# A change to a kernel

A Trainium2 kernel in Tile for eight cores. Each change is traced through the code before it is run; then its result is given, and at the end why.

## The inputs

From the reference program:

~~~python
D_MODEL = 1024
BATCH = 1
SEQ = 512
DEPTH = 2
N_MIXERS = 2
ATTN_PAIRS = ((128, 1), (512, 4), (2048, 16))
N_ATTN_GROUPS = len(ATTN_PAIRS)
HEADS_PER_GROUP = 8
HEAD_DIM = D_MODEL // HEADS_PER_GROUP
ATTN_WIDTH = HEADS_PER_GROUP * HEAD_DIM
QKV_WIDTH = N_ATTN_GROUPS * 3 * ATTN_WIDTH
N_ALIBI_HEADS = N_ATTN_GROUPS * HEADS_PER_GROUP
Q_BLOCK = 128
POOL_WINDOWS = (2, 4, 8, 16)
POOL_GROUPS = len(POOL_WINDOWS)
POOL_GROUP_DIM = D_MODEL // POOL_GROUPS
D_FF = ((8 * D_MODEL + 3 * 256 - 1) // (3 * 256)) * 256
N_ATTN_LAYERS = (DEPTH + 1) // 2
N_POOL_LAYERS = DEPTH // 2
RMS_EPS = 1e-6
kernel_name = "dilated_attn_pool_hybrid_trunk"
_drawn_inputs = setup_float32
def setup_float32(seed: int = 0) -> dict:
    key = jax.random.key(0)
    ks = jax.random.split(key, 13)
    f32 = jnp.float32
    nA, nP = N_ATTN_LAYERS, N_POOL_LAYERS
    return {
        "x": jax.random.normal(ks[0], (BATCH, SEQ, D_MODEL), f32),
        "attn_norm": 1.0 + 0.02 * jax.random.normal(ks[1], (nA, D_MODEL), f32),
        "w_qkv": jax.random.normal(ks[2], (nA, D_MODEL, QKV_WIDTH), f32) * D_MODEL ** -0.5,
        "w_attn_out": jax.random.normal(ks[3], (nA, ATTN_WIDTH, D_MODEL), f32) * ATTN_WIDTH ** -0.5,
        "pool_norm": 1.0 + 0.02 * jax.random.normal(ks[4], (nP, D_MODEL), f32),
        "w_pool_in": jax.random.normal(ks[5], (nP, D_MODEL, D_MODEL), f32) * D_MODEL ** -0.5,
        "w_pool_group": jax.random.normal(ks[6], (nP, POOL_GROUPS, POOL_GROUP_DIM, POOL_GROUP_DIM), f32) * POOL_GROUP_DIM ** -0.5,
        "pool_scale": 0.5 + 0.1 * jax.random.normal(ks[7], (nP, D_MODEL), f32),
        "ffn_norm": 1.0 + 0.02 * jax.random.normal(ks[8], (DEPTH, D_MODEL), f32),
        "w_ffn_gate_up": jax.random.normal(ks[9], (DEPTH, D_MODEL, 2 * D_FF), f32) * D_MODEL ** -0.5,
        "w_ffn_down": jax.random.normal(ks[10], (DEPTH, D_FF, D_MODEL), f32) * D_FF ** -0.5,
        "final_norm": 1.0 + 0.02 * jax.random.normal(ks[11], (D_MODEL,), f32),
    }
def setup_float32(seed=0):
    import zlib
    import numpy as np
    out = dict(_drawn_inputs(seed))
    spreads = {}
    factors = {'attn_norm': 4.712, 'pool_norm': 7.691, 'ffn_norm': 2.917, 'final_norm': 2.83}
    for name, (base, spread) in spreads.items():
        noise = np.random.default_rng([zlib.crc32(name.encode()), seed]).standard_normal(out[name].shape)
        drawn = base * np.exp(spread * noise) if base else spread * noise
        out[name] = __import__('jax').numpy.asarray(drawn.astype(out[name].dtype))
    for name, factor in factors.items():
        out[name] = (out[name] * factor).astype(out[name].dtype)
    return out
def setup_inputs():
    return {k: jnp.asarray(v).astype(jnp.bfloat16) for k, v in setup_float32(0).items()}
~~~

## The kernel

This version passes the check below.

~~~python
import numpy as np
import ml_dtypes
import concourse.bass as bass
import concourse.tile as tile
from concourse import mybir
BF = mybir.dt.bfloat16
F32 = mybir.dt.float32
F32R = mybir.dt.float32r
ALU = mybir.AluOpType
ACTF = mybir.ActivationFunctionType
AX = mybir.AxisListType
GROUP = [list(range(8))]
CORES = ("core_a", "core_b", "hbm")
EPS = 1e-6
ENG = mybir.EngineType
NEG = -1.0e30
def input_shard_spec():
    return {
        "w_attn_out": (None, None, CORES),
        "w_ffn_down": (None, None, CORES),
        "ffn_norm": (None, CORES),
        "pool_norm": (None, CORES),
        "pool_scale": (None, CORES),
    }
def _token_order():
    s = np.arange(128)
    return 4 * (s % 32) + s // 32
def _tables():
    bf = ml_dtypes.bfloat16
    tok = _token_order()
    c_bf = np.eye(128, dtype=np.float32).astype(bf)
    slopes = np.exp2(-8.0 * np.arange(1, 25, dtype=np.float32) / 24).reshape(3, 8)
    sl = np.zeros((8, 128, 3), np.float32)
    for h in range(8):
        sl[h, :, :] = slopes[:, h][None, :]
    q = tok
    dist = np.full((128, 2, 4, 128), NEG, np.float32)
    for v in range(2):
        d = 128 + q[:, None] - q[None, :]
        dist[:, v, 1] = np.where(d <= 128, -d, NEG)
        d = q[:, None] - q[None, :]
        dist[:, v, 2] = np.where(d >= 0, -d, NEG)
        for slot, n in ((0, 2 + v), (3, v)):
            i = 32 * n + q // 4
            j = np.arange(64)
            dd = i[:, None] - j[None, :]
            dist[:, v, slot, 0:64] = np.where(dd >= 0, -4.0 * dd, NEG)
            same = (i[:, None] - j[None, :]) % 4 == 0
            dist[:, v, slot, 64:128] = np.where((dd >= 0) & same, -4.0 * dd, NEG)
    dist = dist.reshape(128, 1024).astype(bf)
    band = np.zeros((8, 128, 3, 128), np.float32)
    for core in range(8):
        w = (2, 4, 8, 16)[core // 2]
        for kind in range(3):
            off = 128 if kind == 2 else 0
            lag = off + q[None, :] - q[:, None]
            cnt = np.minimum(q + 1, w) if kind == 0 else np.full(128, w)
            mat = ((lag >= 0) & (lag < w)) / cnt[None, :].astype(np.float32)
            mat = mat - (lag == 0)
            band[core, :, kind, :] = mat
    band = band.astype(bf)
    return c_bf, sl, dist, band
def kernel(tc, ins, outs):
    from contextlib import ExitStack
    nc = tc.nc
    pid = nc.partition_id()
    c_bf_np, sl_np, dist_np, band_np = _tables()
    t_bf = nc.inline_tensor(c_bf_np, name="t_bf")
    t_sl = nc.inline_tensor(sl_np, name="t_sl")
    t_dist = nc.inline_tensor(dist_np, name="t_dist")
    t_band = nc.inline_tensor(band_np, name="t_band")
    x_d = ins["x"][0]
    out_d = outs[0][0]
    wq_d = ins["w_qkv"][0].rearrange("(k p) (b c) -> p k b c", p=128, b=9)
    wo_d = ins["w_attn_out"][0].rearrange("(k p) c -> p k c", p=128)
    wpi_d = ins["w_pool_in"][0].rearrange("(k p) c -> p k c", p=128)
    wpg_d = ins["w_pool_group"][0].rearrange("g (k p) c -> p g k c", p=128)
    wgu_d = [ins["w_ffn_gate_up"][l].rearrange("(k p) (u c) -> p k u c", p=128, u=2) for l in range(2)]
    wd_d = [ins["w_ffn_down"][l].rearrange("(r i) c -> i r c", r=8) for l in range(2)]
    J_ROWS = (128, 128, 96)
    with ExitStack() as ctx:
        sb = ctx.enter_context(tc.sbuf_pool(name="sb", bufs=1))
        wk = ctx.enter_context(tc.sbuf_pool(name="wk", bufs=2))
        ps = ctx.enter_context(tc.psum_pool(name="ps", bufs=1))
        def bank(shape, dtype=F32, name="mm"):
            return ps.tile(shape, dtype, name=name, tag="mm", bufs=8)
        ident_b = sb.tile([128, 128], BF, name="ident_b")
        ident_f = sb.tile([128, 128], F32, name="ident_f")
        ones_r = sb.tile([128, 128], F32R, name="ones_r")
        ones_b = sb.tile([128, 256], BF, name="ones_b")
        slp = sb.tile([128, 3], F32, name="slp")
        dist = sb.tile([128, 2, 4, 128], BF, name="dist", tag="XD")
        bias = sb.tile([128, 2, 4, 128], F32, name="bias")
        band = sb.tile([128, 3, 128], BF, name="band")
        g_rows = sb.tile([8, 128], BF, name="g_rows")
        g_attn_f = sb.tile([128, 8], F32, name="g_attn_f")
        gv_b = sb.tile([128, 4], BF, name="gv_b")
        gv = sb.tile([128, 5], F32, name="gv")
        gfin = sb.tile([128, 128], BF, name="gfin")
        expo = sb.tile([128, 8], F32, name="expo")
        x_nat = [sb.tile([128, 1024], BF, name=f"x_nat{n}", tag=f"X{n}" if n else "weffx") for n in range(4)]
        x_own = sb.tile([128, 4, 128], BF, name="x_own")
        wf = {
            b: sb.tile([128, 8, 128], F32R, name=f"wf{b}", tag=f"W{2 * (b // 3) + b % 3}") for b in (0, 1, 3, 4, 6, 7)
        }
        wv = [sb.tile([128, 8, 128], BF, name=f"wv{g}") for g in range(3)]
        wo = sb.tile([128, 8, 128], BF, name="wo")
        wgu = [[[sb.tile([128, 4, 352], BF, name=f"wgu{l}{u}{a}", tag=f"W{2 * u + a}" if l else f"G{2 * u + a}") for a in range(2)] for u in range(2)] for l in range(2)]
        wd = [[sb.tile([128, 8, 128], BF, name=f"wd{l}{j}", tag=(f"W{4 + j}" if j < 2 else "D3") if l else f"D{j}") for j in range(3)] for l in range(2)]
        wpi = [sb.tile([128, 4, 256], BF, name=f"wpi{a}", tag="XD" if a else "X1") for a in range(2)]
        wpg = sb.tile([128, 2, 128], BF, name="wpg")
        xT = [sb.tile([128, 8, 256], BF, name=f"xT{h}") for h in range(2)]
        xTf = [sb.tile([128, 8, 256], F32R, name=f"xTf{h}") for h in range(2)]
        o_own = [sb.tile([128, 256], BF, name=f"o_own{h}") for h in range(2)]
        o_all = [sb.tile([128, 8, 256], BF, name=f"o_all{h}") for h in range(2)]
        res = [sb.tile([128, 512], F32, name=f"res{s}") for s in range(3)]
        resg = [sb.tile([128, 512], F32, name=f"resg{s}", tag="resg") for s in range(2)]
        xg = [[sb.tile([128, 256], BF, name=f"xg{s}{h}") for h in range(2)] for s in range(3)]
        xa = [[sb.tile([128, 8, 256], BF, name=f"xa{s}{h}") for h in range(2)] for s in range(2)]
        xa.append(xa[0])
        ssc = [[sb.tile([128, 2], F32, name=f"ssc{s}{h}") for h in range(2)] for s in range(3)]
        ssa = [[sb.tile([128, 8, 2], F32, name=f"ssa{s}{h}") for h in range(2)] for s in range(3)]
        hT = [[[sb.tile([128, 256], BF, name=f"hT{l}{h}{j}", tag=f"hT{h}{j}") for j in range(3)] for h in range(2)] for l in range(2)]
        hA = [[[sb.tile([128, 8, 256], BF, name=f"hA{h}{j}") for j in range(3)] for h in range(2)]]
        hA.append(hA[0])
        fin = [sb.tile([128, 72], F32, name=f"fin{n}") for n in range(4)]
        fina = [sb.tile([128, 8, 72], F32, name=f"fina{n}") for n in range(4)]
        shared = [t[:] for t in o_all]
        for h in range(2):
            shared += [xa[s][h][:] for s in range(2)] + [ssa[s][h][:] for s in range(3)]
            shared += [hA[0][h][j][:] for j in range(3)]
        shared += [t[:] for t in fina]
        n_sems = 2 + 6 + 6 + 12 + 4
        cc = ctx.enter_context(tc.collective(replica_groups=GROUP, shared_outs=shared, sems=n_sems))
        ctx.enter_context(tc.manual_schedule(engines={ENG.PE, ENG.Activation, ENG.DVE, ENG.Pool, ENG.SP}))
        sem_it = iter(cc.sems)
        def gather(dst, src):
            sem = next(sem_it)
            inc = cc.remote_dma_broadcast_einops(dst, src, remote_sem=sem, repeat="R p f -> S p R f")
            cc.wait_inc(sem, inc, acquire=[dst])
        st = {}
        def load_x(n):
            nc.sync.dma_start(
                out=x_nat[n][:], in_=x_d[128 * n : 128 * n + 128, :].rearrange("(i c) d -> c i d", c=4)
            )
        def load_wq(b):
            src = wq_d[:, :, b, bass.ds(pid * 128, 128)]
            if b % 3 == 2:
                nc.sync.dma_start(out=wv[b // 3][:], in_=src)
            else:
                st[b] = wk.tile([128, 8, 128], BF, name="wst", tag="y", bufs=4)
                nc.sync.dma_start(out=st[b][:], in_=src)
        def conv(b):
            nc.gpsimd.tensor_copy(wf[b][:], st[b][:])
        def load_ffn(l):
            for u in range(2):
                for a in range(2):
                    nc.sync.dma_start(
                        out=wgu[l][u][a][:],
                        in_=wgu_d[l][:, 4 * a : 4 * a + 4, u, bass.ds(pid * 352, 352)],
                    )
            for j in range(3):
                rows = J_ROWS[j]
                nc.sync.dma_start(out=wd[l][j][0:rows], in_=wd_d[l][128 * j : 128 * j + rows])
        load_x(0)
        nc.scalar.dma_start(out=ident_b[:], in_=t_bf[:, :])
        nc.scalar.dma_start(out=g_rows[:], in_=ins["attn_norm"][0].rearrange("(k p) -> k p", p=128))
        load_x(1)
        load_wq(0)
        load_x(2)
        load_wq(1)
        load_x(3)
        load_wq(3)
        load_wq(4)
        nc.vector.memset(ones_b[:], 1.0)
        nc.vector.tensor_copy(ones_r[:], ones_b[:, 0:128])
        nc.gpsimd.memset(expo[:], -0.5)
        nc.scalar.preload_act_table(ACTF.Exp)
        def warm(n):
            w = bank([128, 256])
            for _ in range(n):
                nc.tensor.matmul(w[:], lhsT=ones_b[:, 0:128], rhs=ones_b[:], start=True, stop=True)
        def rstd_cols(dst, sumsq, cols):
            t = wk.tile([128, 8], F32, name="rs_t")
            nc.vector.tensor_scalar(t[:, 0:cols], sumsq, 1.0 / 1024, EPS, ALU.mult, ALU.add)
            nc.gpsimd.tensor_tensor(dst, t[:, 0:cols], expo[:, 0:cols], ALU.pow)
        def rows_diag(rcol):
            dg = wk.tile([128, 2, 128], F32R, name="dg")
            for n in range(2):
                nc.vector.tensor_scalar(dg[:, n], ident_f[:], rcol[:, n : n + 1], None, ALU.mult)
            return dg
        def rows_mm(dst, dg):
            pr = bank([128, 256])
            nc.tensor.matmul(pr[:], lhsT=ones_r[:], rhs=dg[:].rearrange("p n t -> p (n t)"), start=True, stop=True)
            nc.scalar.copy(dst, pr[:])
        ss0 = sb.tile([128, 4], F32, name="ss0")
        r0 = sb.tile([128, 4], F32, name="r0")
        rb0 = [sb.tile([128, 256], F32, name=f"rb0{h}") for h in range(2)]
        def x_square(n):
            junk = wk.tile([128, 1024], BF, name="junk", tag="y", bufs=4)
            nc.scalar.activation(junk[:], x_nat[n][:], ACTF.Square, accum_out=ss0[:, n : n + 1])
        def x_transpose(n):
            h, lo = n // 2, 128 * (n % 2)
            pt = bank([128, 8, 128], BF)
            for k in range(8):
                nc.tensor.transpose(pt[:, k, :], x_nat[n][:, 128 * k : 128 * k + 128], ident_b[:])
            nc.vector.tensor_tensor(
                xTf[h][:, :, lo : lo + 128], pt[:],
                g_attn_f[:].unsqueeze(2).to_broadcast([128, 8, 128]), ALU.mult,
            )
        def x_rstd(h):
            rstd_cols(r0[:, 2 * h : 2 * h + 2], ss0[:, 2 * h : 2 * h + 2], 2)
        def x_norm(h, lo, hi, eng):
            eng.tensor_tensor(
                xT[h][:, lo:hi, :], xTf[h][:, lo:hi, :].bitcast(F32),
                rb0[h][:].unsqueeze(1).to_broadcast([128, hi - lo, 256]), ALU.mult,
            )
        qT = [[sb.tile([128, 256], F32R if g == 0 else F32, name=f"qT{g}{h}") for h in range(2)] for g in range(3)]
        kT = [[sb.tile([128, 256], F32R if g == 0 else F32, name=f"kT{g}{h}") for h in range(2)] for g in range(3)]
        v0 = [sb.tile([128, 2, 128], BF, name=f"v0{h}") for h in range(2)]
        v12 = [sb.tile([128, 4, 128], BF, name=f"v12{h}") for h in range(2)]
        def qk_mm(g, j, h):
            acc = bank([128, 256])
            w = wf[3 * g + j]
            for k in range(8):
                nc.tensor.matmul(acc[:], lhsT=w[:, k, :], rhs=xTf[h][:, k, :], start=(k == 0), stop=(k == 7))
            return acc
        def qk_evac(g, j, h, acc):
            if j == 0:
                nc.vector.scalar_tensor_tensor(qT[g][h][:], acc[:], 128.0 ** -0.5, rb0[h][:], ALU.mult, ALU.mult)
            else:
                nc.vector.tensor_tensor(kT[g][h][:], acc[:], rb0[h][:], ALU.mult)
        def qk(g, h):
            for j in range(2):
                qk_evac(g, j, h, qk_mm(g, j, h))
        def v_first(h):
            acc = bank([128, 2, 128])
            for n in range(2):
                for k in range(8):
                    nc.tensor.matmul(
                        acc[:, n, :], lhsT=xT[h][:, k, 128 * n : 128 * n + 128], rhs=wv[0][:, k, :],
                        start=(k == 0), stop=(k == 7),
                    )
            nc.scalar.copy(v0[h][:], acc[:])
        def v_rest(h, eng_copy):
            acc = bank([128, 4, 128])
            for c in range(4):
                for k in range(8):
                    for g in (1, 2):
                        for n in range(2):
                            at = 64 * (g - 1) + 32 * n
                            nc.tensor.matmul(
                                acc[at : at + 32, c, :], lhsT=xT[h][:, k, 128 * n + 32 * c : 128 * n + 32 * c + 32],
                                rhs=wv[g][:, k, :], start=(k == 0), stop=(k == 7), tile_position=(0, at),
                            )
            eng_copy(v12[h][:], acc[:])
        def s_mm(n):
            h, lo = n // 2, 128 * (n % 2)
            first = {0: 2, 1: 1, 2: 0, 3: 0}[n]
            s = bank([128, 4, 128])
            q0 = qT[0][h][:, lo : lo + 128]
            if first <= 1:
                m = n - 1
                nc.tensor.matmul(
                    s[:, 1, :], lhsT=q0, rhs=kT[0][m // 2][:, 128 * (m % 2) : 128 * (m % 2) + 128], start=True, stop=True
                )
            nc.tensor.matmul(s[:, 2, :], lhsT=q0, rhs=kT[0][h][:, lo : lo + 128], start=True, stop=True)
            for slot, kh in ((3, h), (0, 0)):
                if slot == 0 and first > 0:
                    continue
                for g in (1, 2):
                    for c in range(4):
                        keys = kT[g][kh][:].rearrange("p (n c i) -> p n c i", n=2, c=4)[:, :, c, :]
                        nc.tensor.matmul(
                            s[32 * c : 32 * c + 32, slot, 64 * (g - 1) : 64 * g],
                            lhsT=qT[g][h][:, lo + 32 * c : lo + 32 * c + 32], rhs=keys, start=True, stop=True,
                            tile_position=(0, 32 * c),
                        )
            return s, slice(first, 4)
        def s_exp(n, s, sl):
            sneg = wk.tile([128, 4, 128], F32, name="sneg", tag="y", bufs=4)
            nmax = wk.tile([128, 1], F32, name="nmax")
            den = wk.tile([128, 1], F32, name="den")
            prob = wk.tile([128, 4, 128], BF, name="prob")
            nc.vector.tensor_tensor(sneg[:, sl, :], s[:, sl, :], bias[:, n % 2, sl, :], ALU.add)
            nc.vector.tensor_reduce(nmax[:], sneg[:, sl, :], AX.XY, ALU.max, negate=True)
            nc.scalar.activation(prob[:, sl, :], sneg[:, sl, :], ACTF.Exp, bias=nmax[:], accum_out=den[:])
            return prob, den, sl
        def s_norm(prob, den, sl):
            nc.vector.reciprocal(den[:], den[:])
            nc.vector.tensor_scalar(prob[:, sl, :], prob[:, sl, :], den[:], None, ALU.mult)
        def p_transpose(prob, den, sl):
            pt = bank([128, 4, 128], BF)
            pT = wk.tile([128, 4, 128], BF, name="pT")
            for t in range(sl.start, 4):
                nc.tensor.transpose(pt[:, t, :], prob[:, t, :], ident_b[:])
            nc.scalar.copy(pT[:, sl, :], pt[:, sl, :])
            return pT
        def pv_mm(n, o, pT, first):
            h, lo = n // 2, 128 * (n % 2)
            ops = [(o[:, lo : lo + 128], v0[h][:, n % 2, :], pT[:, 2, :])]
            if first <= 1:
                ops.append((o[:, lo : lo + 128], v0[(n - 1) // 2][:, (n - 1) % 2, :], pT[:, 1, :]))
            for slot, kh in ((3, h), (0, 0)):
                if slot == 0 and first > 0:
                    continue
                for c in range(4):
                    at = lo + 32 * c
                    ops.append((o[:, at : at + 32], v12[kh][:, c, :], pT[:, slot, 32 * c : 32 * c + 32]))
            for i, (dst, l, r) in enumerate(ops):
                nc.tensor.matmul(dst, lhsT=l, rhs=r, start=(i == 0), stop=(i == len(ops) - 1), skip_group_check=True)
        rcol = [[sb.tile([128, 2], F32, name=f"rcol{s}{h}") for h in range(2)] for s in range(3)]
        rrow = {
            (s, h): sb.tile([128, 256], F32, name=f"rrow{s}{h}", tag=f"rrow{h}") for s in (0, 2) for h in range(2)
        }
        def publish(s, h, acc):
            hs = slice(256 * h, 256 * h + 256)
            x_new = res[s][:, hs]
            if s == 0:
                nc.vector.tensor_scalar(xg[s][h][:], acc[:], gv[:, 0:1], None, ALU.mult)
            else:
                scale = gv[:, 1:2] if s == 1 else gv[:, 4:5]
                nc.vector.scalar_tensor_tensor(xg[s][h][:], acc[:], scale, resg[s - 1][:, hs], ALU.mult, ALU.add)
            gather(xa[s][h][:], xg[s][h][:])
            if s == 0:
                nc.vector.tensor_copy(x_new, acc[:])
            elif s == 1:
                nc.vector.tensor_tensor(x_new, acc[:], res[0][:, hs], ALU.add)
            else:
                nc.vector.scalar_tensor_tensor(x_new, acc[:], gv[:, 3:4], res[1][:, hs], ALU.mult, ALU.add)
            sq = wk.tile([128, 256], BF, name="sq")
            nc.scalar.activation(sq[:], x_new, ACTF.Square)
            if s < 2:
                nc.scalar.activation(resg[s][:, hs], x_new, ACTF.Copy, scale=gv[:, s + 1 : s + 2])
            return sq
        def send_ss(s, h, sq):
            pc = bank([128, 2])
            for n in range(2):
                nc.tensor.matmul(pc[:, n : n + 1], lhsT=sq[:, 128 * n : 128 * n + 128], rhs=ones_b[:, 0:1], start=True, stop=True)
            nc.vector.tensor_copy(ssc[s][h][:], pc[:])
            gather(ssa[s][h][:], ssc[s][h][:])
        def stats(s, h):
            tot = wk.tile([128, 2], F32, name="tot")
            nc.vector.tensor_reduce(tot[:], ssa[s][h][:].rearrange("p r n -> p n r"), AX.X, ALU.add)
            rstd_cols(rcol[s][h][:], tot[:], 2)
        def w_out(h):
            acc = bank([128, 256])
            for n in range(2):
                nc.tensor.matmul(
                    acc[:, 128 * n : 128 * n + 128], lhsT=x_own[:, 2 * h + n, :], rhs=ident_b[:],
                    start=(n == 0), stop=False, skip_group_check=True,
                )
            for k in range(8):
                nc.tensor.matmul(acc[:], lhsT=wo[:, k, :], rhs=o_all[h][:, k, :], start=False, stop=(k == 7), skip_group_check=True)
            return acc
        def gu_mm(l, h, u, j):
            rows = J_ROWS[j]
            cs = slice(128 * j, 128 * j + rows)
            p = bank([128, 256])
            for k in range(8):
                nc.tensor.matmul(p[0:rows], lhsT=wgu[l][u][k // 4][:, k % 4, cs], rhs=xa[2 * l][h][:, k, :], start=(k == 0), stop=(k == 7))
            return p
        def gu_evac(l, h, j, pg, pu):
            rows = J_ROWS[j]
            r = rrow[2 * l, h]
            gn = wk.tile([128, 256], F32, name="gn")
            sg = wk.tile([128, 256], F32, name="sg")
            nc.vector.tensor_tensor(gn[0:rows], pg[0:rows], r[0:rows], ALU.mult)
            nc.scalar.activation(sg[0:rows], gn[0:rows], ACTF.Silu)
            nc.vector.tensor_tensor(sg[0:rows], sg[0:rows], r[0:rows], ALU.mult)
            nc.vector.tensor_tensor(hT[l][h][j][0:rows], pu[0:rows], sg[0:rows], ALU.mult)
            gather(hA[l][h][j][0:rows], hT[l][h][j][0:rows])
        def gate_up(l, h, after):
            for j in range(3):
                pg = gu_mm(l, h, 0, j)
                pu = gu_mm(l, h, 1, j)
                for f in after.get(j, ()):
                    f()
                gu_evac(l, h, j, pg, pu)
        def down(l, h, between=()):
            acc = bank([128, 256])
            i = 0
            for j in range(3):
                rows = J_ROWS[j]
                for k in range(8):
                    nc.tensor.matmul(acc[:], lhsT=wd[l][j][0:rows, k, :], rhs=hA[l][h][j][0:rows, k, :], start=(i == 0), stop=(i == 23))
                    i += 1
                if j == 0:
                    for f in between:
                        f()
            return acc
        weff = sb.tile([128, 8, 128], BF, name="weff", tag="weffx")
        wpT = [sb.tile([128, 1024], BF, name=f"wpT{c}", tag=f"X{2 + c}") for c in range(2)]
        def fold_transpose(c):
            pt = bank([128, 8, 128], BF)
            for k in range(8):
                nc.tensor.transpose(pt[:, k, :], wpi[k // 4][:, k % 4, 128 * c : 128 * c + 128], ident_b[:])
            nc.scalar.copy(wpT[c][:].rearrange("p (k m) -> p k m", k=8), pt[:])
        def fold_mm(a):
            acc = bank([128, 4, 128])
            for k in range(4):
                for c in range(2):
                    kk = 4 * a + k
                    nc.tensor.matmul(acc[:, k, :], lhsT=wpT[c][:, 128 * kk : 128 * kk + 128], rhs=wpg[:, c, :], start=(c == 0), stop=(c == 1))
            nc.vector.tensor_copy(weff[:, 4 * a : 4 * a + 4, :], acc[:])
        vp = [sb.tile([128, 128], BF, name=f"vp{n}") for n in range(4)]
        def pool_in(h):
            accs = []
            for n in range(2):
                acc = bank([128, 128])
                for k in range(8):
                    nc.tensor.matmul(acc[:], lhsT=xa[1][h][:, k, 128 * n : 128 * n + 128], rhs=weff[:, k, :], start=(k == 0), stop=(k == 7))
                accs.append(acc)
            return accs
        def pool_band(h, accs):
            nc.vector.tensor_scalar(vp[2 * h][:], accs[0][:], rcol[1][h][:, 0:1], None, ALU.mult)
            nc.scalar.activation(vp[2 * h + 1][:], accs[1][:], ACTF.Copy, scale=rcol[1][h][:, 1:2])
            acc = bank([128, 256])
            for n in (2 * h, 2 * h + 1):
                lo = 128 * (n % 2)
                nc.tensor.matmul(acc[:, lo : lo + 128], lhsT=vp[n][:], rhs=band[:, 0 if n == 0 else 1, :], start=True, stop=(n == 0))
                if n > 0:
                    nc.tensor.matmul(acc[:, lo : lo + 128], lhsT=vp[n - 1][:], rhs=band[:, 2, :], start=False, stop=True)
            return acc
        def down_last(n):
            h, lo = n // 2, 128 * (n % 2)
            acc = bank([128, 128])
            nc.tensor.matmul(acc[:], lhsT=res[2][:, 128 * n : 128 * n + 128], rhs=ident_f[:], start=True, stop=False)
            i = 0
            for j in range(3):
                rows = J_ROWS[j]
                for k in range(8):
                    nc.tensor.matmul(acc[:], lhsT=hA[1][h][j][0:rows, k, lo : lo + 128], rhs=wd[1][j][0:rows, k, :], start=False, stop=(i == 23))
                    i += 1
            junk = wk.tile([128, 128], BF, name="junk2")
            nc.scalar.activation(junk[:], acc[:], ACTF.Square, accum_out=fin[n][:, 64:65])
            nc.vector.tensor_tensor(fin[n][:, 0:64].bitcast(BF), acc[:], gfin[:], ALU.mult)
            gather(fina[n][:, :, 0:65], fin[n][:, 0:65])
        def finish(n):
            tot = wk.tile([128, 1], F32, name="ftot")
            rf = wk.tile([128, 1], F32, name="frs")
            nc.vector.tensor_reduce(tot[:], fina[n][:, :, 64], AX.X, ALU.add)
            rstd_cols(rf[:], tot[:], 1)
            y = wk.tile([128, 8, 128], BF, name="y", tag="y", bufs=4)
            nc.vector.tensor_scalar(y[:], fina[n][:, :, 0:64].bitcast(BF), rf[:], None, ALU.mult)
            rows = out_d[128 * n : 128 * n + 128, :].rearrange("(i c) d -> c i d", c=4)
            nc.sync.dma_start(out=rows, in_=y[:].rearrange("p r f -> p (r f)"))
        warm(16)
        pg8 = bank([128, 8], BF)
        nc.tensor.transpose(pg8[:], g_rows[:], ident_b[0:8, 0:8])
        nc.vector.tensor_copy(g_attn_f[:], pg8[:])
        nc.vector.tensor_copy(ident_f[:], ident_b[:])
        x_transpose(0)
        x_square(0)
        x_transpose(1)
        x_square(1)
        conv(0)
        x_rstd(0)
        dg = rows_diag(r0[:, 0:2])
        conv(1)
        load_wq(6)
        load_wq(7)
        warm(6)
        a0 = qk_mm(0, 0, 0)
        x_transpose(2)
        x_square(2)
        rows_mm(rb0[0][:], dg)
        a1 = qk_mm(0, 1, 0)
        qk_evac(0, 0, 0, a0)
        qk_evac(0, 1, 0, a1)
        x_transpose(3)
        x_square(3)
        conv(3)
        x_rstd(1)
        dg = rows_diag(r0[:, 2:4])
        conv(4)
        load_wq(2)
        load_wq(5)
        load_wq(8)
        nc.sync.dma_start(out=slp[:], in_=t_sl[bass.ds(pid, 1), :, :].squeeze(0))
        nc.sync.dma_start(out=dist[:].rearrange("p a b c -> p (a b c)"), in_=t_dist[:, :])
        for n in range(4):
            nc.sync.dma_start(
                out=x_own[:, n, :],
                in_=x_d[128 * n : 128 * n + 128, bass.ds(pid * 128, 128)].rearrange("(i c) d -> c i d", c=4),
            )
        nc.sync.dma_start(out=wo[:], in_=wo_d)
        for i, nm in enumerate((("ffn_norm", 0), ("pool_norm", 0), ("ffn_norm", 1), ("pool_scale", 0))):
            nc.sync.dma_start(out=gv_b[:, i : i + 1], in_=ins[nm[0]][nm[1]].rearrange("(p o) -> p o", o=1))
        load_ffn(0)
        grp = pid // 2
        qk(1, 0)
        rows_mm(rb0[1][:], dg)
        conv(6)
        conv(7)
        x_norm(0, 0, 8, nc.gpsimd)
        qk(0, 1)
        qk(1, 1)
        qk(2, 0)
        nc.vector.tensor_scalar(bias[:, :, 1:3, :], dist[:, :, 1:3, :], slp[:, 0:1], None, ALU.mult)
        for v in range(2):
            nc.vector.tensor_scalar(bias[:, v, 0:4:3, 0:64], dist[:, v, 0:4:3, 0:64], slp[:, 1:2], None, ALU.mult)
            nc.vector.tensor_scalar(bias[:, v, 0:4:3, 64:128], dist[:, v, 0:4:3, 64:128], slp[:, 2:3], None, ALU.mult)
        for a in range(2):
            nc.sync.dma_start(out=wpi[a][:], in_=wpi_d[:, 4 * a : 4 * a + 4, bass.ds(grp * 256, 256)])
        nc.sync.dma_start(
            out=wpg[:], in_=wpg_d[:, bass.ds(grp, 1), :, bass.ds((pid % 2) * 128, 128)].squeeze(1)
        )
        nc.sync.dma_start(out=band[:], in_=t_band[bass.ds(pid, 1), :, :, :].squeeze(0))
        load_ffn(1)
        nc.sync.dma_start(
            out=gfin[:], in_=ins["final_norm"][bass.ds(pid * 128, 128)].partition_broadcast(128)
        )
        s0 = s_mm(0)
        s1 = s_mm(1)
        p0 = s_exp(0, *s0)
        p1 = s_exp(1, *s1)
        s_norm(*p0)
        s_norm(*p1)
        v_first(0)
        qk(2, 1)
        v_rest(0, nc.vector.tensor_copy)
        x_norm(1, 0, 8, nc.gpsimd)
        t0 = p_transpose(*p0)
        t1 = p_transpose(*p1)
        s2 = s_mm(2)
        s3 = s_mm(3)
        o = bank([128, 256])
        pv_mm(0, o, t0, 2)
        pv_mm(1, o, t1, 1)
        nc.vector.tensor_copy(o_own[0][:], o[:])
        gather(o_all[0][:], o_own[0][:])
        p2 = s_exp(2, *s2)
        p3 = s_exp(3, *s3)
        s_norm(*p2)
        s_norm(*p3)
        nc.vector.tensor_copy(gv[:, 0:4], gv_b[:])
        nc.vector.tensor_tensor(gv[:, 4:5], gv[:, 2:3], gv[:, 3:4], ALU.mult)
        v_first(1)
        v_rest(1, nc.vector.tensor_copy)
        t2 = p_transpose(*p2)
        t3 = p_transpose(*p3)
        o = bank([128, 256])
        pv_mm(2, o, t2, 0)
        pv_mm(3, o, t3, 0)
        nc.vector.tensor_copy(o_own[1][:], o[:])
        gather(o_all[1][:], o_own[1][:])
        nc.scalar.preload_act_table(ACTF.Silu)
        sq0 = publish(0, 0, w_out(0))
        fold_transpose(0)
        send_ss(0, 0, sq0)
        fold_transpose(1)
        fold_mm(0)
        fold_mm(1)
        sq1 = publish(0, 1, w_out(1))
        def rows_now(s, h):
            dgs = rows_diag(rcol[s][h])
            return lambda: rows_mm(rrow[s, h][:], dgs)
        stats(0, 0)
        gate_up(0, 0, {0: [rows_now(0, 0), lambda: send_ss(0, 1, sq1)]})
        stats(0, 1)
        gate_up(0, 1, {0: [rows_now(0, 1)]})
        sqa = publish(1, 0, down(0, 0))
        sqb = publish(1, 1, down(0, 1, [lambda: send_ss(1, 0, sqa)]))
        stats(1, 0)
        pin = pool_in(0)
        send_ss(1, 1, sqb)
        sqa = publish(2, 0, pool_band(0, pin))
        stats(1, 1)
        pin = pool_in(1)
        send_ss(2, 0, sqa)
        sqb = publish(2, 1, pool_band(1, pin))
        stats(2, 0)
        gate_up(1, 0, {0: [rows_now(2, 0), lambda: send_ss(2, 1, sqb)]})
        stats(2, 1)
        gate_up(1, 1, {0: [rows_now(2, 1)]})
        for n in range(4):
            down_last(n)
        for n in range(4):
            finish(n)
~~~

## The check

Each version is built for the chip and then run in the instruction-level simulator with its race detector on. The run must end, and the outputs must be finite and agree with the reference within bounds. A version can fail by a data race, a semaphore race, a deadlock, NaN or inf, wrong values, a read of memory that it has not written, or a refusal by the build. The simulator fills memory that was never written with NaN and refuses most reads of bytes that still belong to an earlier tile. Tile gives a tile its slot at its first write; tiles of one tag take their slots in the order in which the code first writes them, while other ready work may be reordered; a deadlock over slots is found when the kernel is built.

## Change 1, to the kernel above

~~~diff
--- before.py
+++ after.py
@@ -59,15 +59,21 @@
             mat = mat - (lag == 0)
             band[core, :, kind, :] = mat
     band = band.astype(bf)
-    return c_bf, sl, dist, band
+    sel = np.zeros((128, 260), np.float32)
+    p = np.arange(128)
+    for n in range(2):
+        sel[:, 128 * n : 128 * n + 128] = (p[:, None] % 32 == p[None, :] % 32) & ((p[None, :] % 64) // 32 == n)
+    sel[:, 256:260] = p[:, None] // 32 == np.arange(4)[None, :]
+    return c_bf, sl, dist, band, sel
 def kernel(tc, ins, outs):
     from contextlib import ExitStack
     nc = tc.nc
     pid = nc.partition_id()
-    c_bf_np, sl_np, dist_np, band_np = _tables()
+    c_bf_np, sl_np, dist_np, band_np, sel_np = _tables()
     t_bf = nc.inline_tensor(c_bf_np, name="t_bf")
     t_sl = nc.inline_tensor(sl_np, name="t_sl")
     t_dist = nc.inline_tensor(dist_np, name="t_dist")
+    t_sel = nc.inline_tensor(sel_np, name="t_sel")
     t_band = nc.inline_tensor(band_np, name="t_band")
     x_d = ins["x"][0]
     out_d = outs[0][0]
@@ -88,6 +94,7 @@
         ident_f = sb.tile([128, 128], F32, name="ident_f")
         ones_r = sb.tile([128, 128], F32R, name="ones_r")
         ones_b = sb.tile([128, 256], BF, name="ones_b")
+        sel = sb.tile([128, 260], F32, name="sel")
         slp = sb.tile([128, 3], F32, name="slp")
         dist = sb.tile([128, 2, 4, 128], BF, name="dist", tag="XD")
         bias = sb.tile([128, 2, 4, 128], F32, name="bias")
@@ -115,7 +122,7 @@
         o_all = [sb.tile([128, 8, 256], BF, name=f"o_all{h}") for h in range(2)]
         res = [sb.tile([128, 512], F32, name=f"res{s}") for s in range(3)]
         resg = [sb.tile([128, 512], F32, name=f"resg{s}", tag="resg") for s in range(2)]
-        xg = [[sb.tile([128, 256], BF, name=f"xg{s}{h}") for h in range(2)] for s in range(3)]
+        xg = [[sb.tile([128, 256], BF, name=f"xg{s}{h}", tag=f"xg{s % 2}{h}") for h in range(2)] for s in range(3)]
         xa = [[sb.tile([128, 8, 256], BF, name=f"xa{s}{h}") for h in range(2)] for s in range(2)]
         xa.append(xa[0])
         ssc = [[sb.tile([128, 2], F32, name=f"ssc{s}{h}") for h in range(2)] for s in range(3)]
@@ -150,18 +157,21 @@
             else:
                 st[b] = wk.tile([128, 8, 128], BF, name="wst", tag="y", bufs=4)
                 nc.sync.dma_start(out=st[b][:], in_=src)
-        def conv(b):
-            nc.gpsimd.tensor_copy(wf[b][:], st[b][:])
-        def load_ffn(l):
-            for u in range(2):
-                for a in range(2):
-                    nc.sync.dma_start(
-                        out=wgu[l][u][a][:],
-                        in_=wgu_d[l][:, 4 * a : 4 * a + 4, u, bass.ds(pid * 352, 352)],
-                    )
-            for j in range(3):
-                rows = J_ROWS[j]
-                nc.sync.dma_start(out=wd[l][j][0:rows], in_=wd_d[l][128 * j : 128 * j + rows])
+        def conv(b, eng=None, lo=0, hi=8):
+            (eng or nc.gpsimd).tensor_copy(wf[b][:, lo:hi, :], st[b][:, lo:hi, :])
+        def load_after(load, inst):
+            tc.add_manual_dep(
+                load.ins, inst.ins.name,
+                mybir.DependencyInfo(mybir.DependencyClass.Sync, mybir.DependencyReason.DATA),
+                reason="keeps the exchange ahead of the load",
+            )
+        def load_gu(l, u, a):
+            return nc.sync.dma_start(
+                out=wgu[l][u][a][:], in_=wgu_d[l][:, 4 * a : 4 * a + 4, u, bass.ds(pid * 352, 352)]
+            )
+        def load_down(l, j):
+            rows = J_ROWS[j]
+            return nc.sync.dma_start(out=wd[l][j][0:rows], in_=wd_d[l][128 * j : 128 * j + rows])
         load_x(0)
         nc.scalar.dma_start(out=ident_b[:], in_=t_bf[:, :])
         nc.scalar.dma_start(out=g_rows[:], in_=ins["attn_norm"][0].rearrange("(k p) -> k p", p=128))
@@ -196,25 +206,33 @@
         ss0 = sb.tile([128, 4], F32, name="ss0")
         r0 = sb.tile([128, 4], F32, name="r0")
         rb0 = [sb.tile([128, 256], F32, name=f"rb0{h}") for h in range(2)]
+        rv12 = [sb.tile([128, 4], F32, name=f"rv12{h}") for h in range(2)]
         def x_square(n):
-            junk = wk.tile([128, 1024], BF, name="junk", tag="y", bufs=4)
-            nc.scalar.activation(junk[:], x_nat[n][:], ACTF.Square, accum_out=ss0[:, n : n + 1])
-        def x_transpose(n):
+            junk = xT[n // 2][:, 4 * (n % 2) : 4 * (n % 2) + 4, :].rearrange("p k t -> p (k t)")
+            nc.scalar.activation(junk, x_nat[n][:], ACTF.Square, accum_out=ss0[:, n : n + 1])
+        def x_transpose(n, k_act):
             h, lo = n // 2, 128 * (n % 2)
             pt = bank([128, 8, 128], BF)
             for k in range(8):
                 nc.tensor.transpose(pt[:, k, :], x_nat[n][:, 128 * k : 128 * k + 128], ident_b[:])
             nc.vector.tensor_tensor(
-                xTf[h][:, :, lo : lo + 128], pt[:],
-                g_attn_f[:].unsqueeze(2).to_broadcast([128, 8, 128]), ALU.mult,
+                xTf[h][:, 0:k_act, lo : lo + 128], pt[:, 0:k_act, :],
+                g_attn_f[:, 0:k_act].unsqueeze(2).to_broadcast([128, k_act, 128]), ALU.mult,
             )
+            for k in range(k_act, 8):
+                nc.scalar.activation(xTf[h][:, k, lo : lo + 128], pt[:, k, :], ACTF.Copy, scale=g_attn_f[:, k : k + 1])
         def x_rstd(h):
             rstd_cols(r0[:, 2 * h : 2 * h + 2], ss0[:, 2 * h : 2 * h + 2], 2)
-        def x_norm(h, lo, hi, eng):
-            eng.tensor_tensor(
-                xT[h][:, lo:hi, :], xTf[h][:, lo:hi, :].bitcast(F32),
-                rb0[h][:].unsqueeze(1).to_broadcast([128, hi - lo, 256]), ALU.mult,
-            )
+        def x_cast(h):
+            nc.scalar.copy(xT[h][:], xTf[h][:].bitcast(F32))
+        def v_scales(h):
+            mk = wk.tile([128, 2, 4], F32, name="mk")
+            for n in range(2):
+                nc.vector.tensor_scalar(mk[:, n], sel[:, 256:260], r0[:, 2 * h + n : 2 * h + n + 1], None, ALU.mult)
+            pv = bank([128, 4])
+            for n in range(2):
+                nc.tensor.matmul(pv[:], lhsT=sel[:, 128 * n : 128 * n + 128], rhs=mk[:, n], start=(n == 0), stop=(n == 1))
+            nc.vector.tensor_copy(rv12[h][:], pv[:])
         qT = [[sb.tile([128, 256], F32R if g == 0 else F32, name=f"qT{g}{h}") for h in range(2)] for g in range(3)]
         kT = [[sb.tile([128, 256], F32R if g == 0 else F32, name=f"kT{g}{h}") for h in range(2)] for g in range(3)]
         v0 = [sb.tile([128, 2, 128], BF, name=f"v0{h}") for h in range(2)]
@@ -241,8 +259,9 @@
                         acc[:, n, :], lhsT=xT[h][:, k, 128 * n : 128 * n + 128], rhs=wv[0][:, k, :],
                         start=(k == 0), stop=(k == 7),
                     )
-            nc.scalar.copy(v0[h][:], acc[:])
-        def v_rest(h, eng_copy):
+            for n in range(2):
+                nc.scalar.activation(v0[h][:, n, :], acc[:, n, :], ACTF.Copy, scale=r0[:, 2 * h + n : 2 * h + n + 1])
+        def v_rest(h):
             acc = bank([128, 4, 128])
             for c in range(4):
                 for k in range(8):
@@ -253,7 +272,9 @@
                                 acc[at : at + 32, c, :], lhsT=xT[h][:, k, 128 * n + 32 * c : 128 * n + 32 * c + 32],
                                 rhs=wv[g][:, k, :], start=(k == 0), stop=(k == 7), tile_position=(0, at),
                             )
-            eng_copy(v12[h][:], acc[:])
+            nc.vector.tensor_tensor(
+                v12[h][:], acc[:], rv12[h][:].unsqueeze(2).to_broadcast([128, 4, 128]), ALU.mult
+            )
         def s_mm(n):
             h, lo = n // 2, 128 * (n % 2)
             first = {0: 2, 1: 1, 2: 0, 3: 0}[n]
@@ -313,14 +334,16 @@
         rrow = {
             (s, h): sb.tile([128, 256], F32, name=f"rrow{s}{h}", tag=f"rrow{h}") for s in (0, 2) for h in range(2)
         }
+        sent = {}
         def publish(s, h, acc):
             hs = slice(256 * h, 256 * h + 256)
             x_new = res[s][:, hs]
             if s == 0:
-                nc.vector.tensor_scalar(xg[s][h][:], acc[:], gv[:, 0:1], None, ALU.mult)
+                xg_inst = nc.vector.tensor_scalar(xg[s][h][:], acc[:], gv[:, 0:1], None, ALU.mult)
             else:
                 scale = gv[:, 1:2] if s == 1 else gv[:, 4:5]
-                nc.vector.scalar_tensor_tensor(xg[s][h][:], acc[:], scale, resg[s - 1][:, hs], ALU.mult, ALU.add)
+                xg_inst = nc.vector.scalar_tensor_tensor(xg[s][h][:], acc[:], scale, resg[s - 1][:, hs], ALU.mult, ALU.add)
+            sent[s, h] = xg_inst
             gather(xa[s][h][:], xg[s][h][:])
             if s == 0:
                 nc.vector.tensor_copy(x_new, acc[:])
@@ -370,13 +393,15 @@
             nc.vector.tensor_tensor(sg[0:rows], sg[0:rows], r[0:rows], ALU.mult)
             nc.vector.tensor_tensor(hT[l][h][j][0:rows], pu[0:rows], sg[0:rows], ALU.mult)
             gather(hA[l][h][j][0:rows], hT[l][h][j][0:rows])
-        def gate_up(l, h, after):
+        def gate_up(l, h, mid, tail):
             for j in range(3):
                 pg = gu_mm(l, h, 0, j)
+                for f in mid.get(j, ()):
+                    f()
                 pu = gu_mm(l, h, 1, j)
-                for f in after.get(j, ()):
+                gu_evac(l, h, j, pg, pu)
+                for f in tail.get(j, ()):
                     f()
-                gu_evac(l, h, j, pg, pu)
         def down(l, h, between=()):
             acc = bank([128, 256])
             i = 0
@@ -445,39 +470,14 @@
             nc.vector.tensor_scalar(y[:], fina[n][:, :, 0:64].bitcast(BF), rf[:], None, ALU.mult)
             rows = out_d[128 * n : 128 * n + 128, :].rearrange("(i c) d -> c i d", c=4)
             nc.sync.dma_start(out=rows, in_=y[:].rearrange("p r f -> p (r f)"))
-        warm(16)
-        pg8 = bank([128, 8], BF)
-        nc.tensor.transpose(pg8[:], g_rows[:], ident_b[0:8, 0:8])
-        nc.vector.tensor_copy(g_attn_f[:], pg8[:])
-        nc.vector.tensor_copy(ident_f[:], ident_b[:])
-        x_transpose(0)
-        x_square(0)
-        x_transpose(1)
-        x_square(1)
-        conv(0)
-        x_rstd(0)
-        dg = rows_diag(r0[:, 0:2])
-        conv(1)
+        grp = pid // 2
         load_wq(6)
         load_wq(7)
-        warm(6)
-        a0 = qk_mm(0, 0, 0)
-        x_transpose(2)
-        x_square(2)
-        rows_mm(rb0[0][:], dg)
-        a1 = qk_mm(0, 1, 0)
-        qk_evac(0, 0, 0, a0)
-        qk_evac(0, 1, 0, a1)
-        x_transpose(3)
-        x_square(3)
-        conv(3)
-        x_rstd(1)
-        dg = rows_diag(r0[:, 2:4])
-        conv(4)
         load_wq(2)
         load_wq(5)
         load_wq(8)
         nc.sync.dma_start(out=slp[:], in_=t_sl[bass.ds(pid, 1), :, :].squeeze(0))
+        nc.sync.dma_start(out=sel[:], in_=t_sel[:, :])
         nc.sync.dma_start(out=dist[:].rearrange("p a b c -> p (a b c)"), in_=t_dist[:, :])
         for n in range(4):
             nc.sync.dma_start(
@@ -487,57 +487,89 @@
         nc.sync.dma_start(out=wo[:], in_=wo_d)
         for i, nm in enumerate((("ffn_norm", 0), ("pool_norm", 0), ("ffn_norm", 1), ("pool_scale", 0))):
             nc.sync.dma_start(out=gv_b[:, i : i + 1], in_=ins[nm[0]][nm[1]].rearrange("(p o) -> p o", o=1))
-        load_ffn(0)
-        grp = pid // 2
-        qk(1, 0)
-        rows_mm(rb0[1][:], dg)
-        conv(6)
-        conv(7)
-        x_norm(0, 0, 8, nc.gpsimd)
-        qk(0, 1)
-        qk(1, 1)
-        qk(2, 0)
-        nc.vector.tensor_scalar(bias[:, :, 1:3, :], dist[:, :, 1:3, :], slp[:, 0:1], None, ALU.mult)
-        for v in range(2):
-            nc.vector.tensor_scalar(bias[:, v, 0:4:3, 0:64], dist[:, v, 0:4:3, 0:64], slp[:, 1:2], None, ALU.mult)
-            nc.vector.tensor_scalar(bias[:, v, 0:4:3, 64:128], dist[:, v, 0:4:3, 64:128], slp[:, 2:3], None, ALU.mult)
         for a in range(2):
             nc.sync.dma_start(out=wpi[a][:], in_=wpi_d[:, 4 * a : 4 * a + 4, bass.ds(grp * 256, 256)])
         nc.sync.dma_start(
             out=wpg[:], in_=wpg_d[:, bass.ds(grp, 1), :, bass.ds((pid % 2) * 128, 128)].squeeze(1)
         )
+        for u in range(2):
+            for a in range(2):
+                load_gu(0, u, a)
+        for j in range(3):
+            load_down(0, j)
         nc.sync.dma_start(out=band[:], in_=t_band[bass.ds(pid, 1), :, :, :].squeeze(0))
-        load_ffn(1)
         nc.sync.dma_start(
             out=gfin[:], in_=ins["final_norm"][bass.ds(pid * 128, 128)].partition_broadcast(128)
         )
+        warm(16)
+        pg8 = bank([128, 8], BF)
+        nc.tensor.transpose(pg8[:], g_rows[:], ident_b[0:8, 0:8])
+        nc.vector.tensor_copy(g_attn_f[:], pg8[:])
+        nc.vector.tensor_copy(ident_f[:], ident_b[:])
+        x_transpose(0, 5)
+        conv(0, nc.vector, 0, 3)
+        conv(0, None, 3, 8)
+        x_transpose(1, 5)
+        x_square(0)
+        x_square(1)
+        warm(6)
+        a0 = qk_mm(0, 0, 0)
+        conv(1)
+        x_rstd(0)
+        dg = rows_diag(r0[:, 0:2])
+        x_transpose(2, 5)
+        a1 = qk_mm(0, 1, 0)
+        x_square(2)
+        conv(3)
+        x_transpose(3, 5)
+        rows_mm(rb0[0][:], dg)
+        x_square(3)
+        qk_evac(0, 0, 0, a0)
+        qk_evac(0, 1, 0, a1)
+        conv(4)
+        x_rstd(1)
+        dg = rows_diag(r0[:, 2:4])
+        qk(1, 0)
+        rows_mm(rb0[1][:], dg)
+        x_cast(0)
+        conv(6)
+        conv(7)
+        qk(0, 1)
+        qk(1, 1)
+        x_cast(1)
+        qk(2, 0)
+        nc.gpsimd.tensor_scalar(bias[:, :, 1:3, :], dist[:, :, 1:3, :], slp[:, 0:1], None, ALU.mult)
+        for v in range(2):
+            nc.gpsimd.tensor_scalar(bias[:, v, 0:4:3, 0:64], dist[:, v, 0:4:3, 0:64], slp[:, 1:2], None, ALU.mult)
+            nc.gpsimd.tensor_scalar(bias[:, v, 0:4:3, 64:128], dist[:, v, 0:4:3, 64:128], slp[:, 2:3], None, ALU.mult)
         s0 = s_mm(0)
         s1 = s_mm(1)
         p0 = s_exp(0, *s0)
         p1 = s_exp(1, *s1)
+        v_scales(0)
+        v_scales(1)
         s_norm(*p0)
         s_norm(*p1)
+        qk(2, 1)
         v_first(0)
-        qk(2, 1)
-        v_rest(0, nc.vector.tensor_copy)
-        x_norm(1, 0, 8, nc.gpsimd)
+        s2 = s_mm(2)
+        s3 = s_mm(3)
+        v_rest(0)
         t0 = p_transpose(*p0)
         t1 = p_transpose(*p1)
-        s2 = s_mm(2)
-        s3 = s_mm(3)
+        p2 = s_exp(2, *s2)
         o = bank([128, 256])
         pv_mm(0, o, t0, 2)
         pv_mm(1, o, t1, 1)
         nc.vector.tensor_copy(o_own[0][:], o[:])
         gather(o_all[0][:], o_own[0][:])
-        p2 = s_exp(2, *s2)
         p3 = s_exp(3, *s3)
         s_norm(*p2)
         s_norm(*p3)
         nc.vector.tensor_copy(gv[:, 0:4], gv_b[:])
         nc.vector.tensor_tensor(gv[:, 4:5], gv[:, 2:3], gv[:, 3:4], ALU.mult)
         v_first(1)
-        v_rest(1, nc.vector.tensor_copy)
+        v_rest(1)
         t2 = p_transpose(*p2)
         t3 = p_transpose(*p3)
         o = bank([128, 256])
@@ -547,22 +579,33 @@
         gather(o_all[1][:], o_own[1][:])
         nc.scalar.preload_act_table(ACTF.Silu)
         sq0 = publish(0, 0, w_out(0))
+        for u in range(2):
+            for a in range(2):
+                load_after(load_gu(1, u, a), sent[0, 0])
         fold_transpose(0)
         send_ss(0, 0, sq0)
         fold_transpose(1)
+        sq1 = publish(0, 1, w_out(1))
         fold_mm(0)
         fold_mm(1)
-        sq1 = publish(0, 1, w_out(1))
         def rows_now(s, h):
             dgs = rows_diag(rcol[s][h])
             return lambda: rows_mm(rrow[s, h][:], dgs)
+        hold = {}
+        def rows_next(s, h):
+            def f():
+                stats(s, h)
+                hold[s, h] = rows_diag(rcol[s][h])
+            return f
+        def rows_put(s, h):
+            return lambda: rows_mm(rrow[s, h][:], hold[s, h])
         stats(0, 0)
-        gate_up(0, 0, {0: [rows_now(0, 0), lambda: send_ss(0, 1, sq1)]})
-        stats(0, 1)
-        gate_up(0, 1, {0: [rows_now(0, 1)]})
+        gate_up(0, 0, {0: [lambda: send_ss(0, 1, sq1)], 1: [rows_now(0, 0)]}, {1: [rows_next(0, 1)]})
+        gate_up(0, 1, {0: [rows_put(0, 1)]}, {})
         sqa = publish(1, 0, down(0, 0))
-        sqb = publish(1, 1, down(0, 1, [lambda: send_ss(1, 0, sqa)]))
+        acc = down(0, 1, [lambda: send_ss(1, 0, sqa)])
         stats(1, 0)
+        sqb = publish(1, 1, acc)
         pin = pool_in(0)
         send_ss(1, 1, sqb)
         sqa = publish(2, 0, pool_band(0, pin))
@@ -570,11 +613,16 @@
         pin = pool_in(1)
         send_ss(2, 0, sqa)
         sqb = publish(2, 1, pool_band(1, pin))
+        for j in range(3):
+            load_after(load_down(1, j), sent[2, 1])
         stats(2, 0)
-        gate_up(1, 0, {0: [rows_now(2, 0), lambda: send_ss(2, 1, sqb)]})
-        stats(2, 1)
-        gate_up(1, 1, {0: [rows_now(2, 1)]})
-        for n in range(4):
-            down_last(n)
-        for n in range(4):
-            finish(n)
+        gate_up(1, 0, {0: [lambda: send_ss(2, 1, sqb)], 1: [rows_now(2, 0)]}, {1: [rows_next(2, 1)]})
+        gate_up(1, 1, {0: [rows_put(2, 1)]}, {})
+        down_last(0)
+        down_last(1)
+        finish(0)
+        down_last(2)
+        finish(1)
+        down_last(3)
+        finish(2)
+        finish(3)
~~~

### Trace

1. Hunks in order.
 - `_tables` returns `sel` (128×260 fp32); `t_sel` and SBUF tile `sel` are added.
 - `xg` gets tags `xg{s % 2}{h}`, so stages 0 and 2 share a slot.
 - `conv` takes an engine and a range of k. `load_ffn` becomes `load_gu`/`load_down`, and `load_after` adds manual edges.
 - `x_square` writes its junk into `xT`. `x_transpose` splits its evacuation between DVE and ACT.
 - `x_norm` becomes `x_cast`; `v_scales`, `rv12` and `mk` are added, and the V evacuations scale.
 - `publish` records `sent`. `gate_up` takes `mid` and `tail` and reorders its calls.
 - The main body moves loads forward, moves bias work to Pool, and reorders attention, folds, `rows_*`, `down` and `finish`.

2. `sel` and `v_scales`. `v_rest` puts the token at column 128n+32c+i on partition 64(g-1)+32n+i, chunk c. `mk[p',n,c]` is `r0[p',2h+n]` where p'//32 == c. Column 128n+p of `sel` is 1 where p'%32 == p%32 and (p%64)//32 == n. For p=37, c=2: n=1, p'=64+5=69, so the result is `r0[69,2h+1]`. That token is i=5, c=2, n=1, which matches. The operands are fp32 in SBUF and the output is in PSUM. `sel` is loaded by the SP queue before use. The arithmetic closes.

3. `v_first` scales rows by `r0[:, 2h+n]`. `ss0[:, n]` came from `x_nat[n]`, whose partition order is the column order after the transpose. `x_cast` leaves x unnormalised, so one scale per token is right.

4. Junk in `xT`: n=0 writes k 0..3, n=1 writes k 4..7, 1024 elements each, matching `x_nat`. `x_cast(h)` overwrites all of it from ACT, after the squares, and its readers `v_first`/`v_rest` follow. No stale junk reaches a matmul.

5. Does the split in `x_transpose(n, 5)` make ACT and DVE collide on the bank of `pt`? The Trainium skill says reads by two engines in one bank × quadrant collide. Both are accesses of one PSUM tile, and Tile serialises same-bank pairs of two engines within a tensor. k 0..4 and 5..7 cover all eight blocks of `xTf`.

6. Staging slots: `wst` uses tag `y` with 4 slots: 0, 1, 3, 4 take them, then 6 waits for `conv(0)` and 7 for `conv(1)`. These convs need only loads already queued on SP, so SP is not waiting on itself. `wpi[1]` (tag `XD`) waits for the Pool bias reads of `dist`; those need `slp`, `dist` and `conv(7)`, all loaded earlier on SP. No cycle appears here.

7. Space. Is there still room? Growth is `sel` 1040, `rv12` 2×16 and `mk` 2×32 bytes; the `xg` sharing saves 2×512. The total stays near the limit, so it is added with 32-byte rounding.
 - Constants, gains, bias and dist: about 9400.
 - `x_nat` 8192, `x_own` 1024, `W` tags 24576, `wv` 6144, `wo` 2048, `G` 11264, `D0..D3` 8192, `wpg` 512: 61952.
 - `xT` 8192, `xTf` 16384, `o_own` 1024, `o_all` 8192, `res` 6144, `resg` 2048, `xg` 2048, `xa` 16384, `ssc`+`ssa` 576, `hT` 3072, `hA` 24576, `fin` 1152, `fina` 9216: 99008.
 - `rb0` 2048, `qT`/`kT` 12288, `v0`/`v12` 3072, `rrow` 2048, `vp` 1024, `sel` 1056, small ones about 320: 21856.
 - `wk`: about 20416.
 The sum is about 212632 against about 208 KiB, so it fits narrowly.

8. Does the `xg` sharing overwrite a source still being sent? `xg[2][h]` is written after the gather of `xg[0][h]`, and the release of a tile depends on all its accessors. The slot's wait covers it.

9. `load_after(load_gu(1, u, a), sent[0, 0])`: the load is traced after `publish(0, 0, ...)`, so the edge points at an earlier DVE instruction. `load_down(1, j)` follows `sent[2, 1]` likewise, and its data is first read in `down_last`. These edges add no cycle.

10. `gate_up`, by hand, for the call
 `gate_up(0, 0, {0: [lambda: send_ss(0, 1, sq1)], 1: [rows_now(0, 0)]}, {1: [rows_next(0, 1)]})`.
 - Building the argument runs `rows_diag(rcol[0][0])` at once, but the returned lambda `rows_mm(rrow[s, h][:], dgs)` runs only when `mid` is visited at its key, 1.
 - j=0: `pg = gu_mm(0,0,0,0)`; `mid.get(0)` runs only `send_ss(0, 1, sq1)`; `pu = gu_mm(...)`; then `gu_evac(0, 0, 0, pg, pu)`.
 - `gu_evac` does `r = rrow[2 * l, h]`, that is `rrow[0, 0]`, and `nc.vector.tensor_tensor(gn[0:rows], pg[0:rows], r[0:rows], ALU.mult)`. That reads 128 rows of `rrow[0, 0]`.
 - j=1: `pg`, then `mid.get(1)` runs `rows_mm`, whose `nc.scalar.copy(dst, pr[:])` is the write of `rrow[0, 0]`.
 Question: does anything write `rrow[0, 0]` earlier? The tile is made in the `rrow` dictionary with tag `rrow0`; only `rows_mm(rrow[s, h][:], ...)` inside `rows_now` and `rows_put` writes these tiles, and no earlier call names (0, 0). `rb0` is another tile. In the old code `after` had `rows_now(0, 0)` under key 0 and ran before `gu_evac`; that order is gone.
 So at j=0 the DVE reads a tile with no earlier write in program order. Dependencies follow trace order, so the later copy becomes a write after read and does not supply the value.

11. The remaining calls. `gate_up(0, 1, {0: [rows_put(0, 1)]}, {})` writes `rrow[0, 1]` in `mid` at j=0, before its evacuation; `hold[0, 1]` was set by `rows_next` in the tail at j=1 of the previous call. That one is in order. `gate_up(1, 0, ...)` repeats the fault: `rows_now(2, 0)` sits under key 1 while j=0 reads `rrow[2, 0]`, a tile whose first write also comes later.

12. The closing order `down_last(0)`, `down_last(1)`, `finish(0)`, ... keeps each `finish(n)` after its own gather, so nothing new arises there.

13. Weighing. The value layout, slots, space and loads hold. The j=0 evacuation of `gate_up(0, 0)` reads `rrow[0, 0]` before any instruction writes it, on every schedule. The tile takes its slot only at its first write, so no valid bytes stand behind that read. NaN from the unwritten memory would be a consequence of the same read, so the forecast is a read of unwritten memory, with any build-time stop on it the same fault.

Verdict before the run: it reads memory that it has not written, or goes out of bounds (chance of passing: 2 in 100).

### Result

The version read memory that it had not written, or went out of bounds.

~~~text
concourse.bass_interp.WorkerFailure: Worker process crashed during simulation: 1 (exit code 1), 3 (exit code 1), 5 (exit code 1), 7 (exit code 1), 8 (exit code 1)
Worker 1 raised RuntimeError: Attempt to read data for sbuf tensor rrow00_269 (id: 146) accessed memory that's uninitialized
(The other workers' errors are in this exception's `raised`, and on stderr.)
~~~

## Trying a fix

Steps 10 and 11 found it. The message's `rrow00` is `rrow[0, 0]`, read uninitialized on worker 1 at `j=0` while `rows_now(0, 0)` waits under key 1. Key 1 of `gate_up(1, 0, ...)` repeats the slip for `rrow[2, 0]`. Both rows must be written before the first `gu_evac`.

~~~diff
--- before.py
+++ after.py
@@ -601,5 +601,5 @@
             return lambda: rows_mm(rrow[s, h][:], hold[s, h])
         stats(0, 0)
-        gate_up(0, 0, {0: [lambda: send_ss(0, 1, sq1)], 1: [rows_now(0, 0)]}, {1: [rows_next(0, 1)]})
+        gate_up(0, 0, {0: [lambda: send_ss(0, 1, sq1), rows_now(0, 0)]}, {1: [rows_next(0, 1)]})
         gate_up(0, 1, {0: [rows_put(0, 1)]}, {})
         sqa = publish(1, 0, down(0, 0))
@@ -617,5 +617,5 @@
             load_after(load_down(1, j), sent[2, 1])
         stats(2, 0)
-        gate_up(1, 0, {0: [lambda: send_ss(2, 1, sqb)], 1: [rows_now(2, 0)]}, {1: [rows_next(2, 1)]})
+        gate_up(1, 0, {0: [lambda: send_ss(2, 1, sqb), rows_now(2, 0)]}, {1: [rows_next(2, 1)]})
         gate_up(1, 1, {0: [rows_put(2, 1)]}, {})
         down_last(0)
~~~

Each `rows_mm` now precedes the first `gu_evac`, so both tiles hold data when read. No tile or byte is added; `pg`, `pc`, `pr` and `pu` fit in eight banks. The statistics were sent by every core before the wait, so no cycle is seen. Code past the crash, such as the `xg` sharing, late `load_down` and closing order, has not been run yet and could hide a second fault; its order looks sound by reading. Chance of passing: 89 in 100.

The patched version passed the check.

The pass confirms that moving `rows_now` to key 0 of both calls cures the fault; it also ran the `xg` sharing, late `load_down` and new closing order. The two hunks were not tested apart, and nothing was run on a chip. Given up is the placing of each row product behind the j=0 up product and evacuation, an order that no valid version can keep, because that evacuation reads the row. A place after `pu`, just ahead of `gu_evac`, would also serve.

## Why change 1 failed

A read traced before the first write has no producer; dependencies only make the later write wait for it. This follows from the code and the message. Before the change, `rows_now(0, 0)` stood under key 0 of `after`, which ran ahead of `gu_evac`. The message does not name the reading instruction; the DVE multiply at j=0 is likely, being the first reader.

No chip was run. As the failing code stands, the DVE would multiply by whatever bytes are there and `gather` would send the result to all cores.

The trace in hindsight. Step 10 decided it, by walking the first trip of the loop by hand.

Rechecked: the `sel` example gives partition 69; the space sum, with constants at 9376, comes to 212608 against about 208 KiB, within the trace's "about"; the `y` slots, the `xg` sharing and `rows_put(0, 1)` hold.

Had only the first call been mended, step 11's repeat of the fault would have remained in the code; the patched version mends both. The failing run settles that the build completes, so step 13's aside on a build-time stop does not apply, and the patched version's pass settles the doubts over space and the SP queue.

To carry over. When callbacks are moved between hooks of an unrolled loop, run the first trip by hand and check that the callback that first writes a tile is traced before the body's first read of it.
